# Scalar engine's staging loop for the expert gate matrix, with its opening trip taken out of the loop

A Trainium2 kernel in raw Bass, reviewed for correctness before it was run.

## The reference

~~~python
import jax, jax.numpy as jnp
from jax import lax
import numpy as np
D_MODEL = 1024
BATCH = 1
SEQ = 128
DEPTH = 2
DEC_BATCH = 1
DEC_SEQ = 256
PAST_LEN = 128
GRID_W = 64
D_FOURIER = 256
N_FOURIER_GROUPS = 4
FOURIER_GROUP_DIM = D_FOURIER // N_FOURIER_GROUPS
NA_HEADS = 8
NA_HEAD_DIM = 64
D_NA = NA_HEADS * NA_HEAD_DIM
NA_MAX_ROWS = 8
NA_COLS = 16
NA_COL_BLOCK = 16
NA_BAND = 32
POOL_WINDOWS = (2, 4, 8, 16)
N_POOL_GROUPS = 4
D_POOL = 256
POOL_GROUP_DIM = D_POOL // N_POOL_GROUPS
D_IN = D_FOURIER + 3 * D_NA + D_POOL
IN_SPLITS = (D_FOURIER, D_FOURIER + D_NA, D_FOURIER + 2 * D_NA, D_FOURIER + 3 * D_NA)
N_BRANCHES = 3
PEER_HEADS = 8
PEER_N_KEYS = 128
PEER_N_EXPERTS = PEER_N_KEYS * PEER_N_KEYS
PEER_D_KEY = 256
PEER_TOPK = 16
TOKEN_BLOCK = 128
DENSE_BLOCK_THRESHOLD = 2048
EPS = 1e-6
NEG_INF = -1e30
kernel_name = "hybrid_dit_fnet_natten_pool_peer_step"
def rmsnorm(x, g):
    xf = x.astype(jnp.float32)
    y = xf * lax.rsqrt(jnp.mean(xf * xf, axis=-1, keepdims=True) + EPS)
    return (y * g.astype(jnp.float32)).astype(x.dtype)
def adaln(cvec, w_ada, b_ada):
    m = jax.nn.silu(cvec) @ w_ada + b_ada
    return [t[:, None, :] for t in jnp.split(m, 6, axis=-1)]
def fourier_mix(zf):
    B, L, _ = zf.shape
    z = zf.astype(jnp.float32).reshape(B, L, N_FOURIER_GROUPS, FOURIER_GROUP_DIM)
    r = jnp.fft.fft2(z, axes=(1, 3), norm="ortho").real
    return r.reshape(B, L, D_FOURIER).astype(zf.dtype)
def pool_mix(zp, w_pool_grp, pool_scale):
    B, L, _ = zp.shape
    z = zp.astype(jnp.float32).reshape(B, L, N_POOL_GROUPS, POOL_GROUP_DIM)
    cs = jnp.concatenate([jnp.zeros((B, 1, N_POOL_GROUPS, POOL_GROUP_DIM), jnp.float32),
                          jnp.cumsum(z, axis=1)], axis=1)
    t = jnp.arange(L)[:, None]
    half = jnp.array([w // 2 for w in POOL_WINDOWS], dtype=jnp.int32)[None, :]
    lo = jnp.clip(t - half, 0, L)
    hi = jnp.clip(t + half, 0, L)
    gi = jnp.arange(N_POOL_GROUPS)[None, :]
    win_sum = cs[:, hi, gi] - cs[:, lo, gi]
    mean = win_sum / (hi - lo).astype(jnp.float32)[None, :, :, None]
    d = (mean - z).astype(zp.dtype)
    y = jnp.einsum('blgc,gce->blge', d, w_pool_grp) * pool_scale.reshape(N_POOL_GROUPS, POOL_GROUP_DIM)
    return y.reshape(B, L, D_POOL)
def _attend(q, k, v):
    s = jnp.einsum('bqhd,bhkd->bhqk', q, k).astype(jnp.float32)
    p = jax.nn.softmax(s, axis=-1).astype(v.dtype)
    return jnp.einsum('bhqk,bhkd->bqhd', p, v)
def dense_attention(q, k, v):
    B, L, H, dh = q.shape
    if k.shape[2] < DENSE_BLOCK_THRESHOLD:
        return _attend(q, k, v)
    qb = q.reshape(B, L // TOKEN_BLOCK, TOKEN_BLOCK, H, dh).transpose(1, 0, 2, 3, 4)
    ob = lax.map(lambda qq: _attend(qq, k, v), qb)
    return ob.transpose(1, 0, 2, 3, 4).reshape(B, L, H, dh)
def neighbourhood_attention(q, k, v, ck, cv, rel_bias):
    B, N, H, dh = q.shape
    rows = N // GRID_W
    wr = min(NA_MAX_ROWS, rows)
    ncb = GRID_W // NA_COL_BLOCK
    r = jnp.arange(rows)
    kr = jnp.clip(r - wr // 2, 0, rows - wr)[:, None] + jnp.arange(wr)[None, :]
    qc = jnp.arange(ncb)[:, None] * NA_COL_BLOCK + jnp.arange(NA_COL_BLOCK)[None, :]
    kcb = (jnp.clip(jnp.arange(ncb) * NA_COL_BLOCK - NA_COL_BLOCK // 2, 0, GRID_W - NA_BAND)[:, None]
           + jnp.arange(NA_BAND)[None, :])
    cstart = jnp.clip(qc - NA_COLS // 2, 0, GRID_W - NA_COLS)
    valid = (kcb[:, None, :] >= cstart[:, :, None]) & (kcb[:, None, :] < cstart[:, :, None] + NA_COLS)
    nl = wr * NA_BAND
    valid = jnp.broadcast_to(valid[:, :, None, :], (ncb, NA_COL_BLOCK, wr, NA_BAND)).reshape(
        ncb, 1, NA_COL_BLOCK, nl)
    dr = kr - r[:, None] + (NA_MAX_ROWS - 1)
    dc = jnp.clip(kcb[:, None, :] - qc[:, :, None], -(NA_COLS - 1), NA_COLS - 1) + (NA_COLS - 1)
    bias = rel_bias[:, dr[:, None, None, :, None], dc[None, :, :, None, :]]
    bias = bias.transpose(1, 2, 0, 3, 4, 5).reshape(rows, ncb, H, NA_COL_BLOCK, nl)
    qg = q.reshape(B, rows, ncb, NA_COL_BLOCK, H, dh)
    ridx = kr[:, None, :, None]
    cidx = kcb[None, :, None, :]
    kg = k.reshape(B, rows, GRID_W, H, dh)[:, ridx, cidx].reshape(B, rows, ncb, nl, H, dh)
    vg = v.reshape(B, rows, GRID_W, H, dh)[:, ridx, cidx].reshape(B, rows, ncb, nl, H, dh)
    s_loc = jnp.einsum('brjqhd,brjkhd->brjhqk', qg, kg).astype(jnp.float32) + bias.astype(jnp.float32)
    s_loc = jnp.where(valid, s_loc, NEG_INF)
    s_ctx = jnp.einsum('brjqhd,bhkd->brjhqk', qg, ck).astype(jnp.float32)
    p = jax.nn.softmax(jnp.concatenate([s_loc, s_ctx], axis=-1), axis=-1).astype(v.dtype)
    o = (jnp.einsum('brjhqk,brjkhd->brjqhd', p[..., :nl], vg)
         + jnp.einsum('brjhqk,bhkd->brjqhd', p[..., nl:], cv))
    return o.reshape(B, N, H * dh)
def peer_ffn(h, peer_wq, peer_keys, peer_u, peer_v):
    B, L, D = h.shape
    q = (h @ peer_wq).reshape(B, L, PEER_HEADS, 2, PEER_D_KEY // 2)
    s = jnp.einsum('blhpc,hpnc->blhpn', q, peer_keys).astype(jnp.float32)
    sv, si = lax.top_k(s, PEER_TOPK)
    cand = (sv[..., 0, :, None] + sv[..., 1, None, :]).reshape(B, L, PEER_HEADS, PEER_TOPK * PEER_TOPK)
    cid = (si[..., 0, :, None] * PEER_N_KEYS + si[..., 1, None, :]).reshape(
        B, L, PEER_HEADS, PEER_TOPK * PEER_TOPK)
    top, pos = lax.top_k(cand, PEER_TOPK)
    eid = jnp.take_along_axis(cid, pos, axis=-1)
    g = jax.nn.softmax(top, axis=-1).astype(h.dtype)
    nb = (B * L) // TOKEN_BLOCK
    hb = h.reshape(nb, TOKEN_BLOCK, D)
    eb = eid.reshape(nb, TOKEN_BLOCK, PEER_HEADS * PEER_TOPK)
    gb = g.reshape(nb, TOKEN_BLOCK, PEER_HEADS * PEER_TOPK)
    def expert_block(args):
        hh, ee, gg = args
        act = jax.nn.gelu(jnp.einsum('tkd,td->tk', peer_u[ee], hh))
        return jnp.einsum('tk,tkd->td', gg * act, peer_v[ee])
    out = lax.map(expert_block, (hb, eb, gb))
    return out.reshape(B, L, D)
def trunk_layer(x, cvec, ctx_kv, w_ada, b_ada, g_attn, g_ffn, w_in, w_fourier, w_pool_grp, pool_scale,
                w_pool, rel_bias, w_attn, w_gate, b_gate, w_out, peer_wq, peer_keys, peer_u, peer_v):
    shift1, scale1, gate1, shift2, scale2, gate2 = adaln(cvec, w_ada, b_ada)
    B, L, _ = x.shape
    h = rmsnorm(x, g_attn) * (1 + scale1) + shift1
    zf, zq, zk, zv, zp = jnp.split(h @ w_in, IN_SPLITS, axis=-1)
    q = zq.reshape(B, L, NA_HEADS, NA_HEAD_DIM) * (NA_HEAD_DIM ** -0.5)
    k = zk.reshape(B, L, NA_HEADS, NA_HEAD_DIM)
    v = zv.reshape(B, L, NA_HEADS, NA_HEAD_DIM)
    if ctx_kv is None:
        kc = k.transpose(0, 2, 1, 3)
        vc = v.transpose(0, 2, 1, 3)
        attn = dense_attention(q, kc, vc).reshape(B, L, D_NA)
        state = (kc, vc)
    else:
        attn = neighbourhood_attention(q, k, v, ctx_kv[0], ctx_kv[1], rel_bias)
        state = None
    branch_f = fourier_mix(zf) @ w_fourier
    branch_a = attn @ w_attn
    branch_p = pool_mix(zp, w_pool_grp, pool_scale) @ w_pool
    gf, ga, gp = jnp.split(jax.nn.sigmoid(h @ w_gate + b_gate), N_BRANCHES, axis=-1)
    x = x + gate1 * ((gf * branch_f + ga * branch_a + gp * branch_p) @ w_out)
    h2 = rmsnorm(x, g_ffn) * (1 + scale2) + shift2
    x = x + gate2 * peer_ffn(h2, peer_wq, peer_keys, peer_u, peer_v)
    return x, state
def setup_inputs(seed: int = 0) -> dict:
    key = jax.random.key(seed)
    ks = jax.random.split(key, 32)
    def nrm(k, shape, scale):
        return jax.random.normal(k, shape, jnp.float32) * scale
    return {
        "x_prompt": nrm(ks[0], (BATCH, SEQ, D_MODEL), 1.0),
        "x_sample": nrm(ks[1], (DEC_BATCH, DEC_SEQ, D_MODEL), 1.0),
        "cache_k": nrm(ks[2], (DEC_BATCH, DEPTH, NA_HEADS, PAST_LEN, NA_HEAD_DIM), 1.0),
        "cache_v": nrm(ks[3], (DEC_BATCH, DEPTH, NA_HEADS, PAST_LEN, NA_HEAD_DIM), 1.0),
        "c": nrm(ks[4], (DEC_BATCH, D_MODEL), 1.0),
        "c_ctx": nrm(ks[5], (D_MODEL,), 1.0),
        "w_ada": nrm(ks[6], (DEPTH, D_MODEL, 6 * D_MODEL), D_MODEL ** -0.5),
        "b_ada": nrm(ks[7], (DEPTH, 6 * D_MODEL), 0.02),
        "g_attn": 1.0 + nrm(ks[8], (DEPTH, D_MODEL), 0.02),
        "g_ffn": 1.0 + nrm(ks[9], (DEPTH, D_MODEL), 0.02),
        "w_in": nrm(ks[10], (DEPTH, D_MODEL, D_IN), D_MODEL ** -0.5),
        "w_fourier": nrm(ks[11], (DEPTH, D_FOURIER, D_MODEL), D_FOURIER ** -0.5),
        "w_pool_grp": nrm(ks[12], (DEPTH, N_POOL_GROUPS, POOL_GROUP_DIM, POOL_GROUP_DIM), POOL_GROUP_DIM ** -0.5),
        "pool_scale": 1.0 + nrm(ks[13], (DEPTH, D_POOL), 0.02),
        "w_pool": nrm(ks[14], (DEPTH, D_POOL, D_MODEL), D_POOL ** -0.5),
        "rel_bias": nrm(ks[15], (DEPTH, NA_HEADS, 2 * NA_MAX_ROWS - 1, 2 * NA_COLS - 1), 0.1),
        "w_attn": nrm(ks[16], (DEPTH, D_NA, D_MODEL), D_NA ** -0.5),
        "w_gate": nrm(ks[17], (DEPTH, D_MODEL, N_BRANCHES * D_MODEL), D_MODEL ** -0.5),
        "b_gate": nrm(ks[18], (DEPTH, N_BRANCHES * D_MODEL), 0.02),
        "w_out": nrm(ks[19], (DEPTH, D_MODEL, D_MODEL), D_MODEL ** -0.5),
        "peer_wq": nrm(ks[20], (DEPTH, D_MODEL, PEER_HEADS * PEER_D_KEY), D_MODEL ** -0.5),
        "peer_keys": nrm(ks[21], (DEPTH, PEER_HEADS, 2, PEER_N_KEYS, PEER_D_KEY // 2), (PEER_D_KEY // 2) ** -0.5),
        "peer_u": nrm(ks[22], (DEPTH, PEER_N_EXPERTS, D_MODEL), D_MODEL ** -0.5),
        "peer_v": nrm(ks[23], (DEPTH, PEER_N_EXPERTS, D_MODEL), PEER_HEADS ** -0.5),
        "g_final": 1.0 + nrm(ks[24], (D_MODEL,), 0.02),
    }
def reference(x_prompt, x_sample, cache_k, cache_v, c, c_ctx, w_ada, b_ada, g_attn, g_ffn, w_in,
              w_fourier, w_pool_grp, pool_scale, w_pool, rel_bias, w_attn, w_gate, b_gate, w_out,
              peer_wq, peer_keys, peer_u, peer_v, g_final):
    cctx = c_ctx[None, :]
    xp = x_prompt
    xs = x_sample
    new_ks = []
    new_vs = []
    for l in range(DEPTH):
        lw = (w_ada[l], b_ada[l], g_attn[l], g_ffn[l], w_in[l], w_fourier[l], w_pool_grp[l],
              pool_scale[l], w_pool[l], rel_bias[l], w_attn[l], w_gate[l], b_gate[l], w_out[l],
              peer_wq[l], peer_keys[l], peer_u[l], peer_v[l])
        xp, (kl, vl) = trunk_layer(xp, cctx, None, *lw)
        new_ks.append(kl)
        new_vs.append(vl)
        xs, _ = trunk_layer(xs, c, (cache_k[:, l], cache_v[:, l]), *lw)
    y_prompt = rmsnorm(xp, g_final)
    y_sample = rmsnorm(xs, g_final)
    new_k = jnp.stack(new_ks, axis=1)
    new_v = jnp.stack(new_vs, axis=1)
    return (y_prompt, y_sample, new_k, new_v)
_drawn_inputs = setup_inputs
def setup_inputs(seed=0):
    import zlib
    import numpy as np
    out = dict(_drawn_inputs(seed))
    spreads = {}
    factors = {'pool_scale': 3.218, 'rel_bias': 4.103, 'b_gate': 4.513, 'g_final': 7.979, 'g_ffn': 3.432}
    for name, (base, spread) in spreads.items():
        noise = np.random.default_rng([zlib.crc32(name.encode()), seed]).standard_normal(out[name].shape)
        drawn = base * np.exp(spread * noise) if base else spread * noise
        out[name] = __import__('jax').numpy.asarray(drawn.astype(out[name].dtype))
    for name, factor in factors.items():
        out[name] = (out[name] * factor).astype(out[name].dtype)
    return out
~~~

## The kernel before

This version passed the check below.

Parts that the change does not touch are left out, as marked.

~~~python
from contextlib import ExitStack
import concourse.bass as bass
from concourse import mybir
from concourse.alu_op_type import AluOpType as ALU
F32 = mybir.dt.float32
F32R = mybir.dt.float32r
U32 = mybir.dt.uint32
ACT = mybir.ActivationFunctionType
AX = mybir.AxisListType.X
P = 128
D = 1024
DEPTH = 2
TB = 3
T = TB * P
KC = D // P
HEADS = 8
DH = 64
GRID = 64
RB = 15 * 31
KEYS = 128
TOPK = 16
EPS = 1e-6
UW = 1024
HB = 512
SLOTS = 4
U_ADA = 0
U_IN = U_ADA + 6 * KC
U_GF = U_IN + 2 * KC
U_WF = U_GF + KC
U_GP = U_WF + 2
U_WP = U_GP + KC
U_GA = U_WP + 2
U_WA = U_GA + KC
U_OUT = U_WA + 4
U_Q = U_OUT + KC
U_PEER = U_Q + 2 * KC
UNITS = U_PEER + 2 * KEYS
PAIRS = UNITS // 2
assert UNITS % SLOTS == 0
C_ADA = 0
C_IN = C_ADA + 12
C_GF = C_IN + 12
C_WF = C_GF + 6
C_GP = C_WF + 6
C_WP = C_GP + 6
C_GA = C_WP + 6
C_WA = C_GA + 6
C_OUT = C_WA + 6
C_Q = C_OUT + 6
C_V = C_Q + 12
ACCS = C_V + 6
assert ACCS % 6 == 0
STEPS = HEADS * TB
X_MOD = 0
X_HT = X_MOD + 8
X_ZT = X_HT + KC
X_FC = X_ZT + 10
X_FP = X_FC + TB
X_PD = X_FP + 2
X_PY = X_PD + 2
X_ATT = X_PY + 2
X_MT = X_ATT + 3 * STEPS
X_H2 = X_MT + KC
X_QT = X_H2 + KC
X_SC = X_QT + 16
X_IT = X_SC + 12
X_G = X_IT + TB
X_U = X_G + T // 4
AUXS = X_U + KEYS
assert AUXS % 2 == 0
GT = 16
GN = 8
GGROUPS = KEYS // GN
BODY = 2 * GN
# ... lines 75 to 79 left out
ATT = att_order()
ATT_USE = {}
# ... lines 82 to 84 left out
def build(nc, a, o):
    with ExitStack() as ctx:
        def sb(name, shape, dt=F32):
            return ctx.enter_context(nc.sbuf_tensor(name, shape, dt))
        def sem(name):
            return ctx.enter_context(nc.semaphore(name))
        X = sb("x", [P, TB, D])
        Z = sb("z", [P, TB, 2 * D])
        Zf = Z[:].rearrange("p t n -> p (t n)")
        XN = Zf[:, 0:TB * D].rearrange("p (t n) -> p t n", t=TB)
        HRAW = Zf[:, TB * D:2 * TB * D].rearrange("p (k t) -> p k t", k=KC)
        M = Z[:, :, 0:D]
        GCH = Zf.rearrange("p (s t n) -> p s t n", s=2, n=GN)
# ... lines 98 to 104 left out
        U = sb("u", [P, 13568])
# ... lines 106 to 108 left out
        BADA = part(0, 6 * D)
        MODR = part(6 * D, 6 * D)
        GTB = part(0, TB * D, r=("p (t n) -> p t n", dict(t=TB)))
        ZFT = part(0, 2 * T, r=("p (c t) -> p c t", dict(c=2)))
        ZCS = part(768, TB * 512, r=("p (t c n) -> p t c n", dict(t=TB, c=2)))
        DT = part(2304, 2 * T, r=("p (c t) -> p c t", dict(c=2)))
        XTMP = part(0, 512)
        QT = part(3072, 4 * T, r=("p (c t) -> p c t", dict(c=4)))
        KT = part(4608, 4 * T, r=("p (c t) -> p c t", dict(c=4)))
        BIAS = part(6144, 4096, r=("p (b h n) -> p b h n", dict(b=2, h=HEADS)))
        S = part(10240, 768, r=("p (s n) -> p s n", dict(s=2)))
        PR = part(11008, 768, r=("p (s n) -> p s n", dict(s=2)))
        PT = part(11776, 768, r=("p (s k q) -> p s k q", dict(s=2, k=3)))
        KCT = part(12544, 512, r=("p (c n) -> p c n", dict(c=4)))
        VC = part(13056, 512)
        KEYT = part(0, 16 * KEYS, r=("p (h n) -> p h n", dict(h=16)))
        PQT = part(2048, 16 * T, r=("p (h t) -> p h t", dict(h=16)))
        CAND = part(2048, 2048, r=("p (h a b) -> p h a b", dict(h=HEADS, a=TOPK)))
        OH = part(4096, 2048, r=("p (h k a) -> p h k a", dict(h=HEADS, k=TOPK)))
        STG = part(4096, 4096, r=("p (s g t n) -> p s g t n", dict(s=2, g=GGROUPS, t=GT)))
        GATE2 = part(2048, 2048, r=("p (c n) -> p c n", dict(c=2)))
        SV = part(8192, 256, r=("p (h k) -> p h k", dict(h=16)))
        SI = part(8448, 256, r=("p (h k) -> p h k", dict(h=16))).bitcast(U32)
        SIF = part(8704, 256, r=("p (h q k) -> p h q k", dict(h=HEADS, q=2)))
        TOP = part(8960, 128, r=("p (h k) -> p h k", dict(h=HEADS)))
        POS = part(9088, 128, r=("p (h k) -> p h k", dict(h=HEADS))).bitcast(U32)
        PA = part(9216, 128, r=("p (h k) -> p h k", dict(h=HEADS))).bitcast(U32)
        PB = part(9344, 128, r=("p (h k) -> p h k", dict(h=HEADS))).bitcast(U32)
        PAB = part(9472, 256, r=("p (q h k) -> p q h k", dict(q=2, h=HEADS)))
        SEL = part(9728, 384, r=("p (q h k) -> p q h k", dict(q=3, h=HEADS)))
        SELf = part(9728, 384, r=("p (q m) -> p q m", dict(q=3)))
        SELT = part(10112, 3 * T, r=("p (q t) -> p q t", dict(q=3)))
        HOT = part(11264, 1024, r=("p (s q n) -> p s q n", dict(s=4, q=2)))
        ACTB = part(12288, 768, r=("p (s t) -> p s t", dict(s=2)))
        GFIN = part(0, D)
# ... lines 144 to 162 left out
        acc = [ctx.enter_context(nc.psum_tensor(f"acc{i}", [P, HB], F32)) for i in range(6)]
        aux = [ctx.enter_context(nc.psum_tensor(f"aux{i}", [P, HB], F32)) for i in range(2)]
        gate_rows = nc.dram_tensor("gate_rows", (2, 2, D), F32, kind="Internal").ap()
        gmat = nc.dram_tensor("gmat", (GGROUPS, P, T * GN), F32, kind="Internal").ap()
        bias_rows = nc.dram_tensor("bias_rows", (DEPTH * HEADS, GRID, RB), F32, kind="Internal").ap()
        toeplitz = nc.dram_tensor("toeplitz", (DEPTH, GRID, HEADS, 7 * GRID), F32, kind="Internal").ap()
# ... lines 169 to 174 left out
        aux_done = sem("aux_done")
        aux_free = sem("aux_free")
        const_landed = sem("const_landed")
        x_landed = sem("x_landed")
# ... lines 179 to 220 left out
        stage_ready = sem("stage_ready")
        stage_stored = [sem("stage_stored0"), sem("stage_stored1")]
        gate2_landed = sem("gate2_landed")
        group_landed = [sem("group_landed0"), sem("group_landed1")]
# ... lines 225 to 229 left out
        NSTG = T // GT
# ... lines 231 to 234 left out
        def _(sp):
# ... lines 236 to 239 left out
            sp.dma_start(X[:, 1:3, :], a["x_sample"].rearrange("(b p) n -> p b n", p=P)).then_inc(x_landed, 16)
            with sp.Fori(0, DEPTH) as l:
                def pairs(u0, u1, source):
                    for i, u in enumerate(range(u0, u1, 2)):
# ... lines 244 to 286 left out
                sp.wait_ge(four_done, l + 1)
                sp.dma_start(GTB, a["b_gate"][bass.ds(l, 1), 0:1, :].to_broadcast([P, TB, D])).then_inc(bgate_landed, 16)
                wg = a["w_gate"][bass.ds(l, 1)].rearrange("o (k s p) n -> p (o k) s n", p=P, s=2)
                pairs(U_GF + 4, U_WF, lambda i: wg[:, i + 2, :, 0:UW])
                pairs(U_WF, U_GP, rows(a["w_fourier"], 0))
                pairs(U_GP, U_GP + 4, rows(a["w_gate"], 2 * UW))
                sp.wait_ge(gtb_free, l * 3 + 1)
                sp.dma_start(GTB, a["b_gate"][bass.ds(l, 1), 2:3, :].to_broadcast([P, TB, D])).then_inc(bgate_landed, 16)
                pairs(U_GP + 4, U_WP, lambda i: wg[:, i + 2, :, 2 * UW:3 * UW])
                pairs(U_WP, U_GA, rows(a["w_pool"], 0))
                pairs(U_GA, U_GA + 4, rows(a["w_gate"], UW))
                sp.wait_ge(gtb_free, l * 3 + 2)
                sp.dma_start(GTB, a["b_gate"][bass.ds(l, 1), 1:2, :].to_broadcast([P, TB, D])).then_inc(bgate_landed, 16)
                pairs(U_GA + 4, U_WA, lambda i: wg[:, i + 2, :, UW:2 * UW])
                pairs(U_WA, U_OUT, rows(a["w_attn"], 0))
                sp.wait_ge(att_done, l + 1)
                for s in range(2):
                    sp.dma_start(Z[:, s, D:2 * D], gate_rows[0, s:s + 1, :].to_broadcast([P, D])).then_inc(gate1_landed, 16)
                pairs(U_OUT, U_Q, rows(a["w_out"], 0))
                pairs(U_Q, U_Q + 4, rows(a["peer_wq"], 0))
                sp.wait_ge(out_done, l + 1)
                sp.dma_start(KEYT, a["keys"][bass.ds(l, 1)].rearrange("o p h n -> (o p) h n")).then_inc(keys_landed, 16)
                wq = a["peer_wq"][bass.ds(l, 1)].rearrange("o (k s p) n -> p (o k) s n", p=P, s=2)
                pairs(U_Q + 4, U_Q + 8, lambda i: wq[:, i + 2, :, 0:UW])
                pairs(U_Q + 8, U_PEER, rows(a["peer_wq"], UW))
                with sp.Fori(0, NSTG // 2) as g:
                    for s in range(2):
                        sp.wait_ge(stage_ready, l * NSTG + g * 2 + s + 1)
                        sp.dma_start(gmat.rearrange("g p (t n) -> p g t n", n=GN)[:, :, bass.ds(g * (2 * GT) + s * GT, GT), :]
                                     .rearrange("p g t n -> p g (t n)"),
                                     STG[:, s].rearrange("p g t n -> p g (t n)")).then_inc(stage_stored[s], 16)
                for s in range(2):
                    sp.wait_ge(stage_stored[s], l * (8 * NSTG) + 8 * NSTG)
                for s in range(2):
                    sp.dma_start(GATE2[:, s, :], gate_rows[1, s:s + 1, :].to_broadcast([P, D])).then_inc(gate2_landed, 16)
                with sp.Fori(0, KEYS // BODY) as i:
                    for k in range(BODY // 2):
                        n = 2 * k
                        if n % GN == 0:
                            s = n // GN
                            sp.wait_ge(w_ready, l * KEYS + i * BODY + n - (GN if s else 0) + 1)
                            sp.dma_start(GCH[:, s].rearrange("p t n -> p (t n)"),
                                         gmat[bass.ds(i * 2 + s, 1)].rearrange("o p n -> (o p) n")).then_inc(group_landed[s], 16)
                        q = U_PEER + 4 * k
                        sp.wait_ge(lo_ready, l * UNITS + i * (2 * BODY) + q + 2)
                        sp.dma_start(raw[:, 0:2, :], a["ut"][bass.ds(l * KEYS + i * BODY + n, 2)].rearrange("s p n -> p s n")).then_inc(pair_landed[0], 16)
                        sp.wait_ge(lo_ready, l * UNITS + i * (2 * BODY) + q + 4)
                        sp.dma_start(raw[:, 2:4, :], a["peer_v"][bass.ds(l * P, P), bass.ds(i * BODY + n, 2), :]).then_inc(pair_landed[1], 16)
            sp.wait_ge(layer_free, DEPTH + 1)
            sp.dma_start(GFIN, a["g_final"].to_broadcast([P, D])).then_inc(gfin_landed, 16)
            sp.wait_ge(y_ready, 1)
            sp.dma_start(o["y_prompt"], X[:, 0, :]).then_inc(y_stored, 16)
            sp.dma_start(o["y_sample"].rearrange("(b p) n -> p b n", p=P), X[:, 1:3, :]).then_inc(y_stored, 16)
            sp.wait_ge(kv_stored, 32 * DEPTH)
            sp.wait_ge(y_stored, 32)
        @block.gpsimd
        def _(pool):
            pool.sem_inc(lo_ready, SLOTS)
            pool.wait_ge(start_ready, 1)
            def root(n):
                pool.wait_ge(ms_ready, n)
                pool.tensor_tensor(rstd[:], ms[:], nhalf[:], ALU.pow).then_inc(rstd_ready, 1)
            def lo(value, slot):
                pool.wait_ge(hi_ready, value)
                pool.tensor_tensor(wlo[:, slot], raw[:, slot], whi[:, slot].bitcast(F32), ALU.subtract).then_inc(lo_ready, 1)
            with pool.Fori(0, DEPTH) as l:
                root(l * 2 + 1)
                with pool.Fori(0, (U_Q + 4) // 4) as i:
                    for s in range(SLOTS):
                        lo(l * UNITS + i * 4 + s + 1, s)
                root(l * 2 + 2)
                with pool.Fori(0, (UNITS - U_Q - 4) // 4) as i:
                    for s in range(SLOTS):
                        lo(l * UNITS + i * 4 + U_Q + 4 + s + 1, s)
            root(2 * DEPTH + 1)
        @block.scalar
        def _(act):
            rb = a["rel_bias"].rearrange("l h r c -> (l h) (r c)")
            act.dma_start(bias_rows, rb.rearrange("n (o c) -> n o c", o=1).to_broadcast([DEPTH * HEADS, GRID, RB]))\
               .then_inc(bias_rows_stored, 16)
            act.wait_ge(bias_rows_stored, 16)
            for n in range(DEPTH):
                for h in range(HEADS):
                    src = bass.AP(tensor=bias_rows.tensor, offset=(n * HEADS + h) * GRID * RB + 4 * 31 + 15,
                                  ap=[[RB - 1, GRID], [31, 7], [1, GRID]])
                    act.dma_start(toeplitz[n, :, h, :].rearrange("q (r k) -> q r k", r=7), src).then_inc(toeplitz_stored, 16)
            act.wait_ge(const_landed, 16 * 9)
            act.activation(cond[:], cond[:], ACT.Silu).then_inc(silu_ready, 1)
            with act.Fori(0, DEPTH) as l:
                def hi(u):
                    q = u // 2
                    act.wait_ge(pair_landed[q % 2], l * (8 * PAIRS) + 16 * (q // 2 + 1))
                    act.wait_ge(unit_used, l * UNITS + u + 1)
                    act.activation(whi[:, u % SLOTS], raw[:, u % SLOTS], ACT.Copy).then_inc(hi_ready, 1)
                for u in range(0, U_GF):
                    hi(u)
                def exps(i):
                    n = P if i % TB == 0 else T
                    act.wait_ge(s_ready, l * STEPS + i + 1)
                    if i >= 2:
                        act.wait_ge(pt_ready, l * STEPS + i - 1)
                    act.activation(PR[:, i % 2, 0:n], S[:, i % 2, 0:n], ACT.Exp, bias=nmax[:, i % 2:i % 2 + 1],
                                   accum_out=rsum[:, i % 2:i % 2 + 1]).then_inc(p_ready, 1)
                def sigmoid(g):
                    for t in range(TB):
                        act.wait_ge(gate_sum, l * 9 + 3 * g + t + 1)
                        act.activation(GTB[:, t], GTB[:, t], ACT.Sigmoid).then_inc(gate_ready, 1)
                for u in range(U_GF, U_OUT):
                    i = u - U_GF
                    hi(u)
                    if i < STEPS:
                        exps(i)
                    if u + 1 in (U_GP, U_GA):
                        sigmoid((U_GP, U_GA).index(u + 1))
                sigmoid(2)
                for u in range(U_OUT, U_PEER):
                    hi(u)
                for t in range(TB):
                    act.wait_ge(top_ready, l * TB + t + 1)
                    act.activation(SEL[:, 2], SEL[:, 2], ACT.Exp).then_inc(exp_ready, 1)
                with act.Fori(0, NSTG // 2) as g:
                    for s in range(2):
                        act.wait_ge(stage_stored[s], l * (8 * NSTG) + g * 16)
                        for j in range(4):
                            use = X_G + 4 * s + j
                            act.wait_ge(aux_done, l * AUXS + g * 8 + use + 1)
                            mm = act.activation(STG[:, s, :, 4 * j:4 * j + 4, :].rearrange("p g t n -> p t g n"),
                                                aux[use % 2][:].rearrange("p (t g n) -> p t g n", t=4, n=GN), ACT.Copy)
                            mm.then_inc(aux_free, 1)
                        act.drain().then_inc(stage_ready, 1)
                with act.Fori(0, KEYS // 2) as k:
                    for j in range(4):
                        act.wait_ge(pair_landed[j // 2], l * (8 * PAIRS) + k * 16 + (4 * U_PEER + 16))
                        act.wait_ge(unit_used, l * UNITS + k * 4 + U_PEER + j + 1)
                        act.activation(whi[:, j], raw[:, j], ACT.Copy).then_inc(hi_ready, 1)
                    for j in range(2):
                        use = X_U + j
                        act.wait_ge(aux_done, l * AUXS + k * 2 + use + 1)
                        act.wait_ge(w_ready, l * KEYS + k * 2 + j + 1)
                        act.activation(ACTB[:, j], aux[use % 2][:, 0:T], ACT.Gelu_apprx_tanh).then_inc(act_ready, 1)
                        act.wait_ge(act_ready, l * KEYS + k * 2 + j + 1)
                        act.sem_inc(aux_free, 1)
        @block.tensor
        def _(pe):
            pe.sem_inc(unit_used, SLOTS)
            pe.wait_ge(const_landed, 16 * 9)
            with pe.Fori(0, DEPTH) as l:
                def unit(u, lt, chunk, use, first, last):
                    pe.wait_ge(lo_ready, l * UNITS + u + 1 + SLOTS)
                    s = u % SLOTS
                    for t in range(TB):
                        if first:
                            for h in range(2):
                                pe.wait_ge(acc_free, l * ACCS + use + 2 * t + h + 1)
                        lh, ll = (x[:, chunk, t * P:(t + 1) * P] for x in lt)
                        for n, (x, w) in enumerate(((lh, whi), (lh, wlo), (ll, whi))):
                            for h in range(2):
                                mm = pe.matmul(accum(use + 2 * t + h)[:], x, w[:, s, h * HB:(h + 1) * HB],
                                               start=first and n == 0, stop=last and n == 2)
                                if last and n == 2:
                                    mm.then_inc(acc_done, 1)
                    pe.drain().then_inc(unit_used, 1)
                def bank(use):
                    pe.wait_ge(aux_free, l * AUXS + use + 1)
                    return aux[use % 2]
                pe.wait_ge(cond_ready, l + 1)
                for p in range(6):
                    for k in range(KC):
                        u = U_ADA + p * KC + k
                        pe.wait_ge(lo_ready, l * UNITS + u + 1 + SLOTS)
                        for h in range(2):
                            use = C_ADA + 2 * p + h
                            if k == 0:
                                pe.wait_ge(acc_free, l * ACCS + use + 1)
                            for n, (x, w) in enumerate(((LTh, whi), (LTh, wlo), (LTl, whi))):
                                mm = pe.matmul(accum(use)[:], x[:, k, 0:P], w[:, u % SLOTS, h * HB:(h + 1) * HB],
                                               start=(k == 0 and n == 0), stop=(k == KC - 1 and n == 2))
                            if k == KC - 1:
                                mm.then_inc(acc_done, 1)
                        pe.drain().then_inc(unit_used, 1)
                pe.wait_ge(modr_ready, l * 6 + 6)
                for n, p in enumerate((0, 1, 3, 4)):
                    for q in range(2):
                        b = bank(X_MOD + 2 * n + q)
                        for j in range(4):
                            at = p * D + (4 * q + j) * P
                            mm = pe.transpose(b[:, j * P:(j + 1) * P], MODR[:, at:at + P], ident[:])
                        mm.then_inc(aux_done, 1)
                def turn(src, base):
                    for k in range(KC):
                        b = bank(base + k)
                        for t in range(TB):
                            mm = pe.transpose(b[:, t * P:(t + 1) * P], src[:, t, k * P:(k + 1) * P], ident[:])
                        mm.then_inc(aux_done, 1)
                pe.wait_ge(xn_ready, l * 2 + 1)
                turn(XN, X_HT)
                pe.wait_ge(ht_ready, l * 3 + 1)
                for p in range(2):
                    for k in range(KC):
                        unit(U_IN + p * KC + k, (LTh, LTl), k, C_IN + 6 * p, k == 0, k == KC - 1)
                pe.wait_ge(z_ready, l + 1)
                for k in range(10):
                    b = bank(X_ZT + k)
                    for t in range(TB):
                        mm = pe.transpose(b[:, t * P:(t + 1) * P], Z[:, t, k * P:(k + 1) * P], ident[:])
                    mm.then_inc(aux_done, 1)
                pe.wait_ge(zt_ready, l + 1)
                for t in range(TB):
                    b = bank(X_FC + t)
                    for c in range(2):
                        mm = pe.matmul(b[:, c * 256:(c + 1) * 256], ZFT[:, c, t * P:(t + 1) * P], dft_c[:], start=True, stop=True)
                    mm.then_inc(aux_done, 1)
                pe.wait_ge(zcs_ready, l + 1)
                for c in range(2):
                    b = bank(X_FP + c)
                    for q in range(2):
                        pe.matmul(b[:, 0:P], ZCS[:, 0, c, q * P:(q + 1) * P], dft_p[:, q, :], start=(q == 0), stop=(q == 1))
                    for n in range(4):
                        t, q = n // 2, n % 2
                        mm = pe.matmul(b[:, P:T], ZCS[:, 1 + t, c, q * P:(q + 1) * P], dft_s[:, t, q, :], start=(n == 0), stop=(n == 3))
                    mm.then_inc(aux_done, 1)
                for c in range(2):
                    b = bank(X_PD + c)
                    for g2 in range(2):
                        g = 2 * c + g2
                        out = b[64 * g2:64 * g2 + 64, :]
                        pe.matmul(out[:, 0:P], Z[:, 0, 1792 + 64 * g:1856 + 64 * g], pool_p[:, g, :], start=True, stop=True)
                        for t in range(2):
                            mm = pe.matmul(out[:, P:T], Z[:, 1 + t, 1792 + 64 * g:1856 + 64 * g], pool_s[:, t, g, :],
                                           start=(t == 0), stop=(t == 1))
                    mm.then_inc(aux_done, 1)
                pe.wait_ge(dt_ready, l + 1)
                pe.wait_ge(cols_landed, l * 96 + 96)
                for c in range(2):
                    pe.matmul(bank(X_PY + c)[:, 0:T], wpg[:, c, :], DT[:, c, :], start=True, stop=True).then_inc(aux_done, 1)
                pe.wait_ge(att_landed, l * (16 * 6) + 16 * 6)
                def attend(kind, i):
                    h, t = i // TB, i % TB
                    r = 64 * (h % 2)
                    b = bank(ATT_USE[kind, i])
                    if kind == "s":
                        q = QT[r:r + 64, h // 2, t * P:(t + 1) * P]
                        if t == 0:
                            mm = pe.matmul(b[:, 0:P], q, KT[r:r + 64, h // 2, 0:P], start=True, stop=True)
                        else:
                            pe.matmul(b[:, 0:256], q, KT[r:r + 64, h // 2, P:T], start=True, stop=True)
                            mm = pe.matmul(b[:, 256:T], q, KCT[r:r + 64, h // 2, :], start=True, stop=True)
                    elif kind == "t":
                        pe.wait_ge(pn_ready, l * STEPS + i + 1)
                        for n in range(1 if t == 0 else 3):
                            mm = pe.transpose(b[:, n * P:(n + 1) * P], PR[:, i % 2, n * P:(n + 1) * P], ident[:])
# ... lines 538 to 577 left out
                for t in range(TB):
                    for q in range(4):
                        b = bank(X_SC + 4 * t + q)
                        for j in range(4):
                            mm = pe.matmul(b[:, j * P:(j + 1) * P], PQT[:, 4 * q + j, t * P:(t + 1) * P], KEYT[:, 4 * q + j, :],
                                           start=True, stop=True)
                        mm.then_inc(aux_done, 1)
                for t in range(TB):
# ... lines 586 to 589 left out
                    mm.then_inc(aux_done, 1)
                with pe.Fori(0, T // GT) as g:
                    for j in range(GT):
                        use = X_G + j // 4
                        if j % 4 == 0:
                            pe.wait_ge(aux_free, l * AUXS + g * (GT // 4) + use + 1)
                        pe.wait_ge(hot_ready, l * T + g * GT + j + 1)
                        mm = pe.matmul(aux[use % 2][:, (j % 4) * P:(j % 4 + 1) * P], HOT[:, j % 4, 0, :], HOT[:, j % 4, 1, :],
                                       start=True, stop=True)
                        if j % 4 == 3:
                            mm.then_inc(aux_done, 1)
                for b in range(6):
                    pe.wait_ge(acc_free, l * ACCS + C_V + b + 1)
                def experts(k, first, last):
                    for j in range(2):
                        pe.wait_ge(lo_ready, l * UNITS + k * 4 + U_PEER + j + 1 + SLOTS)
                        pe.wait_ge(aux_free, l * AUXS + k * 2 + X_U + j + 1)
                        b = aux[(X_U + j) % 2]
                        for c in range(KC):
                            for n, (w, x) in enumerate(((whi, LTh), (whi, LTl), (wlo, LTh))):
# ... lines 610 to 613 left out
                    for j in range(2):
                        pe.wait_ge(lo_ready, l * UNITS + k * 4 + U_PEER + 2 + j + 1 + SLOTS)
                        pe.wait_ge(w_ready, l * KEYS + k * 2 + j + 1 + 2)
                        for t in range(TB):
                            wh, wl = (x[:, j, t * P:(t + 1) * P] for x in (BTh, BTl))
                            for n, (x, w) in enumerate(((wh, whi), (wh, wlo), (wl, whi))):
                                for h in range(2):
                                    mm = pe.matmul(accum(C_V + 2 * t + h)[:], x, w[:, 2 + j, h * HB:(h + 1) * HB],
                                                   start=(first and j == 0 and n == 0), stop=(last and j == 1 and n == 2),
                                                   skip_group_check=True)
                                    if last and j == 1 and n == 2:
                                        mm.then_inc(acc_done, 1)
                        pe.drain().then_inc(unit_used, 1)
                experts(0, True, False)
                with pe.Fori(1, KEYS // 2 - 1) as k:
                    experts(k, False, False)
                experts(KEYS // 2 - 1, False, True)
        @block.vector
        def _(dve):
# ... lines 633 to 635 left out
            dve.sem_inc(acc_free, 6)
            dve.sem_inc(aux_free, 2)
            dve.sem_inc(layer_free, 1)
            dve.sem_inc(w_ready, 2)
# ... lines 640 to 647 left out
            def normalise(n):
                dve.wait_ge(rstd_ready, n)
                for t in range(TB):
                    dve.tensor_scalar(XN[:, t], X[:, t], rstd[:, t:t + 1], None, ALU.mult)
            with dve.Fori(0, DEPTH) as l:
                def bank(use):
                    dve.wait_ge(aux_done, l * AUXS + use + 1)
                    return aux[use % 2]
                def accu(use):
                    dve.wait_ge(acc_done, l * ACCS + use + 1)
# ... lines 658 to 677 left out
                for n in range(4):
                    for q in range(2):
                        b = bank(X_MOD + 2 * n + q)
                        dve.tensor_copy(modc[:, n, :, 4 * q:4 * q + 4],
                                        b[:].rearrange("p (k s c) -> p s k c", k=4, s=2)[:, :, :, 0]).then_inc(aux_free, 1)
                dve.drain().then_inc(mods_done, 1)
                dve.wait_ge(cols_landed, l * 96 + 96)
# ... lines 685 to 689 left out
                def modulated(base, n):
                    for k in range(KC):
                        b = bank(base + k)
                        for s, (c0, c1) in enumerate(((0, P), (P, T))):
                            x = dve.tensor_scalar(HRAW[:, k, c0:c1], b[:, c0:c1], modc[:, 2 * n + 1, s, k:k + 1],
                                                  modc[:, 2 * n, s, k:k + 1], ALU.mult, ALU.add)
                        x.then_inc(aux_free, 1)
                    dve.drain()
                    split(LTh[:], LTl[:], HRAW[:])
# ... lines 699 to 706 left out
                for k in range(10):
# ... lines 708 to 712 left out
                    else:
                        x = dve.tensor_copy(KT[:, k - 6], b[:, 0:T])
                    x.then_inc(aux_free, 1)
                dve.drain().then_inc(zt_ready, 1)
                for t in range(TB):
                    dve.tensor_copy(ZCS[:, t].rearrange("p c n -> p (c n)"), bank(X_FC + t)[:]).then_inc(aux_free, 1)
                dve.drain().then_inc(zcs_ready, 1)
                for c in range(2):
                    split(BTh[:, c], BTl[:, c], bank(X_FP + c)[:, 0:T]).then_inc(aux_free, 1)
                for c in range(2):
                    dve.tensor_copy(DT[:, c], bank(X_PD + c)[:, 0:T]).then_inc(aux_free, 1)
                dve.drain().then_inc(dt_ready, 1)
                for c in range(2):
                    dve.tensor_scalar(ZFT[:, c], bank(X_PY + c)[:, 0:T], pscale[:, c:c + 1], None, ALU.mult).then_inc(aux_free, 1)
                dve.drain()
                split(BTh[:, 6:8], BTl[:, 6:8], ZFT)
# ... lines 729 to 733 left out
                def evacuate(kind, i):
# ... lines 735 to 737 left out
                    if kind == "s":
                        if t == 0:
                            dve.tensor_copy(S[:, s, 0:P], b[:, 0:P]).then_inc(aux_free, 1)
                        else:
                            dve.tensor_tensor(S[:, s, 0:256], b[:, 0:256], BIAS[:, t - 1, h, :], ALU.add)
                            dve.tensor_copy(S[:, s, 256:T], b[:, 256:T]).then_inc(aux_free, 1)
                        dve.drain()
                        dve.tensor_reduce(nmax[:, s:s + 1], S[:, s, 0:P if t == 0 else T], AX, ALU.max, negate=True).then_inc(s_ready, 1)
                    elif kind == "t":
                        n = 1 if t == 0 else 3
                        dve.tensor_copy(PT[:, s, 0:n, :].rearrange("p k q -> p (k q)"), b[:, 0:n * P]).then_inc(aux_free, 1)
                        dve.drain().then_inc(pt_ready, 1)
                    else:
                        at = (slice(r, r + 64), 2 + h // 2, slice(t * P, (t + 1) * P))
                        split(BTh[at], BTl[at], b[r:r + 64, 0:P]).then_inc(aux_free, 1)
                def probabilities(i):
                    s, n = i % 2, P if i % TB == 0 else T
# ... lines 755 to 792 left out
                for k in range(KC):
                    split(LTh[:, k], LTl[:, k], bank(X_MT + k)[:, 0:T]).then_inc(aux_free, 1)
                dve.drain().then_inc(ht_ready, 1)
                def residual(use, gates):
# ... lines 797 to 816 left out
                for k in range(16):
                    dve.tensor_copy(PQT[:, k], bank(X_QT + k)[:, 0:T]).then_inc(aux_free, 1)
                dve.drain().then_inc(pqt_ready, 1)
                for t in range(TB):
                    for q in range(4):
                        dve.tensor_copy(Z[:, t, q * HB:(q + 1) * HB], bank(X_SC + 4 * t + q)[:]).then_inc(aux_free, 1)
                dve.drain()
                def top16(rows):
# ... lines 825 to 835 left out
                for t in range(TB):
# ... lines 837 to 874 left out
                    b = bank(X_IT + t)
                    dve.tensor_copy(SELT[:, :, t * P:(t + 1) * P], b[:, 0:3 * P].rearrange("p (q t) -> p q t", q=3)).then_inc(aux_free, 1)
                    dve.drain().then_inc(selt_ready, 1)
                with dve.Fori(0, T // 4) as g:
                    for j in range(4):
                        dve.wait_ge(aux_done, l * AUXS + g + X_G)
# ... lines 881 to 883 left out
                        dve.drain().then_inc(hot_ready, 1)
                with dve.Fori(0, KEYS // BODY) as i:
                    for n in range(BODY):
                        j, s = n % 2, n // GN
                        if n % GN == 0:
                            dve.wait_ge(group_landed[s], l * (8 * GGROUPS) + i * 16 + 16)
                        dve.wait_ge(act_ready, l * KEYS + i * BODY + n + 1)
                        dve.tensor_tensor(ACTB[:, j], ACTB[:, j], GCH[:, s, :, n % GN], ALU.mult)
                        dve.drain()
                        dve.wait_ge(unit_used, l * UNITS + i * (2 * BODY) + U_PEER + 4 * (n // 2) - 2 + j + 1 + SLOTS)
# ... lines 894 to 904 left out
def _constants():
    import numpy as np
    ident = np.eye(P, dtype=np.float32)
    iota = np.tile(np.arange(P, dtype=np.float32), (P, 1))
# ... lines 909 to 936 left out
_OUTS = {"y_prompt": (128, D), "y_sample": (256, D), "new_k": (DEPTH, HEADS, 128, DH), "new_v": (DEPTH, HEADS, 128, DH)}
def kernel(**inputs):
    import numpy as np
    import concourse.bacc as bacc
    from concourse.bass_utils import run_bass_kernel_spmd as run
    x = {k: np.asarray(v) for k, v in inputs.items()}
    arrays = dict(_constants())
# ... lines 944 to 957 left out
    arrays = {k: np.ascontiguousarray(v) for k, v in arrays.items()}
    nc = bacc.Bacc("TRN2", target_bir_lowering=False, num_devices=1)
    a = {k: nc.dram_tensor("in_" + k, v.shape, F32, kind="ExternalInput").ap() for k, v in arrays.items()}
    o = {k: nc.dram_tensor("out_" + k, shape, F32, kind="ExternalOutput").ap() for k, shape in _OUTS.items()}
# ... lines 962 to 966 left out
~~~

## The change

The scalar engine copies the gate-matrix banks from PSUM into two halves of `STG`, which the sync engine then stores to `gmat`. The body becomes a helper, `stages(g, first)`. It is called once for trip 0 without the wait on earlier stores and then looped from trip 1 with that wait. In trip 0 both halves are already free, because the sync engine drains both store streams before it moves on to the expert phase, so the waits there are redundant.

~~~diff
--- before.py
+++ after.py
@@ -403,18 +403,22 @@
                     hi(u)
                 for t in range(TB):
                     act.wait_ge(top_ready, l * TB + t + 1)
                     act.activation(SEL[:, 2], SEL[:, 2], ACT.Exp).then_inc(exp_ready, 1)
-                with act.Fori(0, NSTG // 2) as g:
+                def stages(g, first):
                     for s in range(2):
-                        act.wait_ge(stage_stored[s], l * (8 * NSTG) + g * 16)
+                        if not first:
+                            act.wait_ge(stage_stored[s], l * (8 * NSTG) + g * 16)
                         for j in range(4):
                             use = X_G + 4 * s + j
                             act.wait_ge(aux_done, l * AUXS + g * 8 + use + 1)
-                            mm = act.activation(STG[:, s, :, 4 * j:4 * j + 4, :].rearrange("p g t n -> p t g n"),
-                                                aux[use % 2][:].rearrange("p (t g n) -> p t g n", t=4, n=GN), ACT.Copy)
-                            mm.then_inc(aux_free, 1)
+                            act.activation(STG[:, s, :, 4 * j:4 * j + 4, :].rearrange("p g t n -> p t g n"),
+                                           aux[use % 2][:].rearrange("p (t g n) -> p t g n", t=4, n=GN), ACT.Copy)\
+                               .then_inc(aux_free, 1)
                         act.drain().then_inc(stage_ready, 1)
+                stages(0, True)
+                with act.Fori(1, NSTG // 2) as g:
+                    stages(g, False)
                 with act.Fori(0, KEYS // 2) as k:
                     for j in range(4):
                         act.wait_ge(pair_landed[j // 2], l * (8 * PAIRS) + k * 16 + (4 * U_PEER + 16))
                         act.wait_ge(unit_used, l * UNITS + k * 4 + U_PEER + j + 1)
~~~

## The check

The check is the build for the chip, then a run in the instruction-level simulator with its race detector on. The run must end, and the outputs must be finite and agree with the reference within bounds. The ways it can end:

A. it passes
B. a data race: two accesses to the same memory (SBUF, PSUM or DRAM) that nothing orders, a PSUM bank conflict among them
C. a semaphore race: a wait that different increments can meet, or an increment or clear that is not ordered with a wait and can change what the wait sees
D. deadlock or hang: instructions wait on each other for ever, whether the build finds the cycle, the simulator stops, or the run times out
E. NaN or inf turns up in an output or on the way
F. wrong values: finite, but they differ from the reference by more than the check allows
G. a read of memory that was never written or still holds another tile's data, or an access out of bounds
H. the build refuses the kernel: no space, an operand or instruction that the hardware rules do not allow, or a check of the builder such as low-precision accumulation
I. the chip stops the program with an error

## The review, before the run

**Removed wait, layer 0.** The old threshold at `g = 0` was `0 * (8 * NSTG) + 0 = 0`, which always holds. Nothing is lost.

**Removed wait, layer 1 (the place that deserves the least trust).** `NSTG = 384 // 16 = 24`. Each `stage_stored[s]` gains 12 × 16 = 192 per layer, and the old threshold was `8 * 24 = 192`, meaning all layer 0 stores of that half had landed. The new code writes `STG[:, s]` in layer 1 without looking at that semaphore. Something else must order the layer 0 store DMAs' reads before these writes.

- After its staging loop the sync engine runs `sp.wait_ge(stage_stored[s], l * (8 * NSTG) + 8 * NSTG)` for both halves.
- Only after that does it issue the expert weight pairs that raise `pair_landed`.
- The scalar engine's expert loop waits `pair_landed[j // 2] >= l * (8 * PAIRS) + k * 16 + (4 * U_PEER + 16)`. With `U_PEER = 120` that is 496 at `l = k = 0`. The 60 earlier pairs give each semaphore 480, so 496 needs the first expert pair, which was issued after the drain of the stores.
- The scalar engine therefore has a happens-before edge from every layer 0 store while still in layer 0. It gets the edge again at every `hi(u)` of layer 1.

The unchanged code already leans on this edge. `BADA`, `KT` and `BIAS` overlay the same columns of `U` in layer 1, and no visible vector or tensor code waits on `stage_stored`. A detector that accepted the old version must already follow the chain through the sync engine.

**Reuse of `STG` inside a layer.** Trips 1 to 11 keep `act.wait_ge(stage_stored[s], l * (8 * NSTG) + g * 16)`. For `g = 1` in layer 0 this is 16, the first store of that half. The last trip waits for 176, and the twelfth store is covered by the sync engine's wait for 192. Layer 1 runs from 208 to 368.

**Semaphore ordering on `stage_stored`.** One half's next store is issued only after `stage_ready` shows the refill. In trips 1 to 11 that refill follows the wait for the previous store. Across layers, the sync engine itself waited for 192 before issuing the store that makes 208. Two stores on one semaphore are never in flight together, so no wait can be met by a different increment.

**`stage_ready`.** The peeled trip gives 2 increments and the loop 11 × 2, for 24 per layer. The sync engine waits for `l * NSTG + g * 2 + s + 1`, up to 24 and then 48. The increment still sits on a drain after the four copies.

**`aux_done` / `aux_free`.** There are 8 uses in trip 0 and 88 in the loop, 96 in all, equal to `T // 4`. `X_G = 154`, so trip 0 in layer 0 waits for 155 to 162, as before. Bank parity `use % 2` is unaffected because `g * 8` is even. Each copy still increments `aux_free` once, now chained directly instead of through `mm`.

**Overlays before trip 0.** `STG` covers columns 4096 to 8191, shared with `OH` and part of `PQT`. The score matmuls that read `PQT` precede the gate matmuls on the tensor engine. The vector engine's selection phase precedes `hot_ready`, which gates the matmul behind `aux_done`. This ordering never depended on the removed wait.

**Deadlock.** Only a wait was removed, and trip 0 fills both halves before needing any store. The sync engine's order is unchanged.

**Build.** A non-zero loop start is already used in `pe.Fori(1, KEYS // 2 - 1)`. Passing a Python 0 matches `experts(0, True, False)`, so `l * AUXS + 0 * 8 + use + 1` is an ordinary expression. The helper is defined and called inside the layer loop, so `l` is in scope. The extra code is one unrolled trip.

**Shapes and numerics.** Access patterns, dtypes and the `ACT.Copy` are identical. Trip 0 writes the same `STG` elements from the same banks.

Chances: A 94%, B 2.5%, C 1%, D 0.8%, E 0.2%, F 0.6%, G 0.3%, H 0.5%, I 0.1%.

Forecast: A

## The result

The version passed the check.

## Which parts matter

Each of these was run through the same check:

- the change without its part at lines 413 to 417 (from `mm = act.activation(STG[:, s, :, 4 * j:4 * j + 4, :].rearrange("p g t `) of the kernel before: deadlocked ("DeadlockException: Deadlock detected! / simulate(): machine quiescent with 6 timeline(s) still parked — deadlock: /   core 0 I-5302: parked on SemWait { wait: SyncWait { sync_type: semaphore, id: 108, ant_name: Some("aux_free"), wait_mode: sem_ge_reg, wait_value: None, wait_reg: Some("PE_tmp_5298") }, receive_overhead_ns: 12 }")

## Why

The change removes one wait and repeats one trip. It holds because the removed wait was already implied by another path, and because the trips still add up.

**The removed wait.** In layer 0 the old threshold `l * (8 * NSTG) + g * 16` is 0 at trip 0, so it never blocked. In layer 1 it is 8 * 24 = 192, meaning that all twelve stores of that half had landed. Without it, the scalar engine's layer 1 writes to `STG[:, s]` need another order after the layer 0 stores' reads.

That order runs through the sync engine. After its staging loop it executes `sp.wait_ge(stage_stored[s], l * (8 * NSTG) + 8 * NSTG)` for both halves. Only then does it issue the expert weight DMAs, which raise `pair_landed`. The scalar engine's expert loop waits for `l * (8 * PAIRS) + k * 16 + (4 * U_PEER + 16)`. With `U_PEER = 120` this is 496 at `l = k = 0`, while the 60 pairs before the expert phase bring each semaphore only to 480. So the scalar engine cannot begin the layer 0 expert loop, and hence cannot reach layer 1, until both store streams have drained. The race detector was on in the passing run, and it reported nothing against this.

**Trips 1 to 11.** These keep their wait, now in `stages(g, False)`. Trip `g` refills a half after `g` stores of it: 16 at trip 1, 176 at trip 11, and 208 to 368 in layer 1. One half never has two stores in flight, since each later store needs `stage_ready` from a refill that followed the earlier store. The first refill of layer 1 is covered by the sync engine's own wait for 192.

**Counts.** `stages(0, True)` gives two `stage_ready` increments and the loop from 1 to 11 gives 22. That makes 24 per layer, which is what `l * NSTG + g * 2 + s + 1` reaches. `aux_free` gets 8 + 88 = 96 increments, one per bank use, equal to `T // 4`. Folding `mm` into a chained `.then_inc(aux_free, 1)` changes nothing.

**The run with a part left out.** Lines 413 to 417 take in the copy and also the place after the drain where the two calls of `stages` are inserted. Leaving that part out keeps `def stages(g, first)` but appears to drop both calls, so no staging copy is issued. The count then gives the reported park. `aux_free` starts at 2 and the 154 uses before `X_G` bring it to 156. The tensor engine's trip 0 waits for 155 at `j = 0` and 156 at `j = 4`, which hold. At `j = 8` it waits for 157, which only the first staging copy could supply. The message names `aux_free` and a PE register, which agrees, but it does not print the awaited value. On that reading, the run shows that the staging copies must be issued. It says nothing about the removed wait.

**Small slips that would break it (not run).** Starting the loop at 0 after the peeled call would run 13 trips. Its first copy would wait again for `aux_done` at 155, already reached, and the counts of `aux_free` and `stage_ready` would drift. Passing `True` in the loop would let trip 1 overwrite a half that a store may still be reading. Removing the sync engine's drain of `stage_stored` would let the expert phase's loads from `gmat` start while the stores to it may still be in flight.

**Not settled.** No run isolates the dropped wait or the sync engine's drain. Whether the peeled trip saves any time is not shown.

## On a chip

No chip run is shown, so the simulated order still has to hold for real DMA completions and drains. The Trainium skill's pages "DMA: Bandwidth & Descriptors" and "PSUM — Partial Sum Buffer" support both: data has landed once the full count of 16 has arrived, and a drain waits until its engine is idle. The code waits for whole multiples of 16 with one store in flight per half, and puts `stage_ready` on `act.drain()`. The effect on time rests on nothing shown.

## The review in hindsight

The review was right. The deciding step was to compute the layer 1 threshold, `8 * 24 = 192`, rather than stop at the harmless 0 of layer 0. It then found a substitute: "496 needs the first expert pair, which was issued after the drain of the stores." The gap between 480 and 496 shows that earlier pairs could not satisfy that wait.

The trip counts for `stage_ready` and the 96 `aux_free` increments showed that no increment was lost, which supports the review's deadlock argument that "Only a wait was removed". The left-out run, if it did drop both calls, shows what happens when those increments are missing.

One supporting argument is weaker than the rest. That a detector "must already follow the chain" was inferred from visible code that overlays the same columns, while many lines are left out. The forecast did not need it.

## What to carry to other kernels

When a loop's first trip is peeled and loses its wait, evaluate that wait on every pass of the enclosing loop: a threshold that is zero on the first pass can be real on the next. If it is real, find another semaphore path from the old reader to the new writer, and check that earlier increments cannot satisfy it. Then recount every semaphore over the peeled trip plus the shortened loop. The run in which the staging copies appear to be gone ended in a deadlock, and the message names a parked wait on `aux_free`.
